# A change to a kernel

A Trainium2 kernel in Tile. Each change is traced through the code before it is run; then its result is given, and at the end why.

## The inputs

From the reference program:

~~~python
D_MODEL = 1024
BATCH = 1
SEQ = 1024
DEPTH = 1
GRID_W = 64
CTX_LEN = 256
N_MOD = 9
D_FF = 2816
MLA_HEADS = 12
QK_NOPE = 64
QK_ROPE = 32
V_HEAD = 64
Q_RANK = 256
KV_RANK = 128
MLA_WIDTH = MLA_HEADS * V_HEAD
SSM_GROUPS = 16
SSM_CH = 16
SSM_WIDTH = SSM_GROUPS * SSM_CH
SSM_STATE = 64
D_MIX = MLA_WIDTH + SSM_WIDTH
D_IN = Q_RANK + KV_RANK + QK_ROPE + SSM_WIDTH
ROPE_BASE = 10000.0
ATTN_SCALE = (QK_NOPE + QK_ROPE) ** -0.5
Q_BLOCK = 128
EPS = 1e-6
DT_MIN = 1e-3
DT_MAX = 1e-1
kernel_name = "hymba_mla_s5_macaron_dit"
_first_inputs = setup_inputs
_narrow_inputs = setup_inputs
~~~

The reference program's inputs, by name, type and shape:

~~~text
x: float32 [1, 1024, 1024]
c: float32 [1, 1024]
ctx: float32 [1, 256, 1024]
c_ctx: float32 [1024]
w_mod: float32 [1, 1024, 9216]
b_mod: float32 [1, 9216]
g_ffn1: float32 [1, 1024]
w_gu1: float32 [1, 1024, 5632]
w_down1: float32 [1, 2816, 1024]
g_mix: float32 [1, 1024]
w_in: float32 [1, 1024, 672]
g_cq: float32 [1, 256]
w_uq: float32 [1, 256, 1152]
g_ckv: float32 [1, 128]
w_ukv: float32 [1, 128, 1536]
lam_re: float32 [1, 2, 16, 64]
lam_im: float32 [1, 2, 16, 64]
log_dt: float32 [1, 2, 16]
b_re: float32 [1, 2, 16, 64, 16]
b_im: float32 [1, 2, 16, 64, 16]
c_re: float32 [1, 2, 16, 16, 64]
c_im: float32 [1, 2, 16, 16, 64]
d_skip: float32 [1, 256]
w_glu: float32 [1, 256, 512]
g_mla_out: float32 [1, 768]
g_ssm_out: float32 [1, 256]
w_out: float32 [1, 1024, 1024]
g_ffn2: float32 [1, 1024]
w_gu2: float32 [1, 1024, 5632]
w_down2: float32 [1, 2816, 1024]
g_final: float32 [1024]
~~~

## The kernel

This version passes the check below. Parts that the changes do not touch are left out, as marked.

~~~python
from contextlib import ExitStack
import numpy as np
import concourse.bass as bass
from concourse import mybir
F32 = mybir.dt.float32
F32R = mybir.dt.float32r
I32 = mybir.dt.int32
AF = mybir.ActivationFunctionType
ALU = mybir.AluOpType
AX = mybir.AxisListType
PSUM = bass.MemoryType.PSUM
DRAM = bass.MemoryType.DRAM
MUL, ADD, SUB, POW = ALU.mult, ALU.add, ALU.subtract, ALU.pow
D = 1024
KT = 8
# ... lines 16 to 22 left out
NKEY = NT * 128
G = 16
CH = 16
LCH = 8
NSEQ = 160
ROW = 2 * 2 * NSEQ + 2 * 2 * 128 + 2 * 2 * 128 + 128
O_T, O_E, O_C, O_K = 0, 4 * NSEQ, 4 * NSEQ + 512, 4 * NSEQ + 1024
MAGIC = 12582912.0
GC = 2
LAG = 3
PLAN = "s10bamsspscMs as1ss0bmpcMss s1s0bamspcsMs a10bsmsspcMss".split()
PVLAG = 2
XNP = (1, 3, 5)
# ... lines 36 to 42 stand in the diff
    def __init__(self, tc, a, out, dbg=None):
        self.tc, self.nc, self.a, self.out = tc, tc.nc, a, out
        self.dbg = dbg or {}
    def pool(self, st, name, bufs=1, space=None, side=None):
        kw = {}
        if space is not None:
            kw["space"] = space
        if side is not None:
            kw["side"] = side
        return st.enter_context(self.tc.tile_pool(name=name, bufs=bufs, reuse_waits="tile", **kw))
    def tt(self, out, a, b, op, eng=None):
        (eng or self.nc.vector).tensor_tensor(out=out, in0=a, in1=b, op=op)
    def ts(self, out, a, s1, op0, s2=None, op1=None, eng=None):
        kw = {} if op1 is None else {"op1": op1}
        (eng or self.nc.vector).tensor_scalar(out=out, in0=a, scalar1=s1, scalar2=s2, op0=op0, **kw)
    def stt(self, out, a, s, b, op0, op1):
        self.nc.vector.scalar_tensor_tensor(out=out, in0=a, scalar=s, in1=b, op0=op0, op1=op1)
# ... lines 60 to 64 left out
    def build(self):
        with self.tc.manual_schedule(), ExitStack() as st:
            self.cst = self.pool(st, "cst")
            self.dram = st.enter_context(self.tc.tile_pool(name="dram", bufs=1, space=DRAM))
            self.small = self.pool(st, "small", bufs=4)
            ap = self.pool(st, "acc")
            self.flat = ap.tile([128, NT * D], F32, name="acc")
            self.acc = [self.flat[:, t * D:(t + 1) * D] for t in range(NT)]
# ... lines 73 to 76 left out
            with ExitStack() as sp:
                self.ps = self.pool(sp, "ps", bufs=4, space=PSUM)
# ... lines 79 to 83 left out
            with ExitStack() as sp:
                self.ps = self.pool(sp, "ps2", bufs=4, space=PSUM)
                self.mix_out_ffn2(sbig)
    def kb(self, lo, hi):
        return self.big[:, lo * 256:hi * 256]
    def bank(self, tag, name):
        return self.ps.tile([128, 512], F32, tag=tag, name=name)
    def setup(self):
        nc, c, a = self.nc, self.cst, self.a
        cc = c.tile([128, KT, 2], F32, name="cc")
        nc.scalar.dma_start(cc, a["cc"])
        self.ident = c.tile([128, 128], F32, name="ident")
        nc.scalar.dma_start(self.ident, a["ident"])
        self.gcol = c.tile([128, 3, KT], F32, name="gcol")
        nc.scalar.dma_start(self.gcol, a["gcol"])
        self.bcol = c.tile([128, 9, KT], F32, name="bcol")
# ... lines 100 to 102 left out
        self.ones = c.tile([128, 128], F32, name="ones")
        nc.vector.memset(self.ones, 1.0)
# ... lines 105 to 107 left out
        self.neg1 = c.tile([128, 1], F32, name="neg1")
        nc.vector.memset(self.neg1, -1.0)
        self.sc = c.tile([128, KT, 2], F32, name="sc")
        nc.scalar.activation(out=self.sc, in_=cc, func=AF.Silu)
        self.r8 = c.tile([128, 32], F32, name="r8")
        d = self.dram
# ... lines 114 to 120 stand in the diff
        self.late = []
        self.mod = {}
    def adaln_first(self, pool):
        nc = self.nc
        wm = {}
        for s in range(2):
            self.mod[0, s] = tuple(self.cst.tile([128, KT], F32, name=f"mod0{x}{s}") for x in "ab")
        def fetch(k):
            wm[k] = pool.tile([128, KT, 2, 128], F32, tag="wm0", name="wm0")
            nc.sync.dma_start(wm[k], self.a["w_mod0"][k])
        row = {}
        def mod_row(k):
            t = self.bank("dn", "adr")
            w = wm.pop(k)
            for kt in range(KT):
                nc.tensor.matmul(t[0:2, 0:256], lhsT=self.sc[:, kt, :], rhs=w[:, kt].rearrange("p c n -> p (c n)"),
                                 start=(kt == 0), stop=(kt == KT - 1))
            row[k] = pool.tile([2, 256], F32, tag="adrow", name="adrow", bufs=2)
            nc.vector.tensor_copy(row[k], t[0:2, 0:256])
        def mod_col(k):
            t, x = self.bank("dn", "adt"), row.pop(k)
            for c in range(2):
                nc.tensor.transpose(t[:, 2 * c:2 * c + 2], x[:, c * 128:(c + 1) * 128], self.ident[0:2, 0:2])
            m = self.small.tile([128, 2, 2], F32, tag="m0", name="m0")
            self.tt(m, t[:, 0:4].rearrange("p (c s) -> p c s", c=2),
                    self.bcol[:, 0:2, k:k + 1].to_broadcast([128, 2, 2]), ADD)
            for s in range(2):
                a, b = (v[:, k:k + 1] for v in self.mod[0, s])
                self.ts(a, m[:, 1, s:s + 1], 1.0, ADD, self.gcol[:, 0, k:k + 1], MUL)
                nc.vector.tensor_copy(b, m[:, 0, s:s + 1])
        return fetch, mod_row, mod_col
    def set_mod(self, which, s, shift, scale):
        av = self.cst.tile([128, KT], F32, name=f"ma{which}{s}")
        self.stt(av, scale, 1.0, self.gcol[:, which, :], ADD, MUL)
# ... lines 155 to 161 stand in the diff
                c, kt = jobs[i]
# ... lines 163 to 200 stand in the diff
                if kt == 0:
                    self.ts(accs[s], wr[i], self.sc[:, kt, s:s + 1], MUL)
# ... lines 203 to 219 stand in the diff
    def s5_pre(self, st):
        nc, a = self.nc, self.a
        V, Q = nc.vector, nc.gpsimd
        keep = self.pool(st, "s5keep")
        sgn = keep.tile([128, 1], F32, name="sgn")
        nc.sync.dma_start(sgn, a["sgn"])
        dsk = keep.tile([128, G], F32, name="dsk")
        nc.sync.dma_start(dsk, a["dskip"])
# ... lines 228 to 235 stand in the diff
            pool = self.pool(s0, "s5small")
            n = [0]
            def sm(tag=None, w=2):
                n[0] += 1
                t = pool.tile([128, w, 32], F32, name=f"q{n[0]}", tag=tag or f"q{n[0]}")
                return t
            par = pool.tile([128, 3, 32], F32, name="par")
            nc.sync.dma_start(par, a["s5par"])
            def exp_parts(x, w, em=False):
                k, t, r, q, s = sm("e0", w), sm("e1", w), sm("e2", w), sm("e3", w), sm(None, w)
                self.ts(k, x, 1.4426950408889634, MUL, MAGIC, ADD)
                self.ts(k, k, MAGIC, SUB)
                self.stt(r, k, -0.693359375, x, MUL, ADD)
                self.stt(r, k, 2.12194440054690583e-4, r, MUL, ADD)
# ... lines 250 to 263 left out
                self.stt(e, ki.bitcast(F32), 1.0, t, SUB, ADD)
# ... lines 265 to 267 left out
            dt, _ = yield from exp_parts(ld, 1)
# ... lines 269 to 279 left out
            mg, em = yield from exp_parts(x, 2, True)
            mag, em1 = mg[:, 0], em[:, 0]
            V.tensor_copy(self.r8, mg[:, 1])
# ... lines 283 to 305 left out
            for _ in range(2):
                t = sm("e0")
                self.tt(t, s, v, MUL)
                self.tt(t, s, t, SUB)
# ... lines 310 to 316 left out
            V.memset(pw[:, 0, 0, :], 1.0)
            V.memset(pw[:, 1, 0, :], 0.0)
            self.tt(pw[:, 0, 1, :], mag, cs[:, 0], MUL)
            self.tt(pw[:, 1, 1, :], mag, s[:, 0], MUL)
            am1, den, t, t1 = (sm(None, 1)[:, 0] for _ in range(4))
            ai = pw[:, 1, 1, :]
            self.tt(am1, v[:, 0], mag, MUL)
            self.tt(am1, em1, am1, SUB)
# ... lines 325 to 327 left out
            V.reciprocal(out=den, in_=den)
            yield 2.5
            self.tt(fr, am1, lr, MUL)
            self.tt(t, ai, li, MUL)
            self.tt(fr, fr, t, ADD)
            self.tt(fr, fr, den, MUL)
            self.tt(fi, ai, lr, MUL)
            self.tt(t, am1, li, MUL)
            self.tt(fi, fi, t, SUB)
            self.tt(fi, fi, den, MUL)
            yield 2.0
            for k in range(2, 9):
                self.tt(t, pw[:, 0, k - 1, :], pw[:, 0, 1, :], MUL)
                self.tt(t1, pw[:, 1, k - 1, :], pw[:, 1, 1, :], MUL)
                self.tt(pw[:, 0, k, :], t, t1, SUB)
                self.tt(t, pw[:, 0, k - 1, :], pw[:, 1, 1, :], MUL)
                self.tt(t1, pw[:, 1, k - 1, :], pw[:, 0, 1, :], MUL)
                self.tt(pw[:, 1, k, :], t, t1, ADD)
                yield 1.3
# ... lines 347 to 372 stand in the diff
                    src = dv(pw)[:, :, i, d]
                    self.copy_p(dv(pwC)[:, :, i if d == 0 else 8 - i, d], src)
# ... lines 375 to 410 stand in the diff
                    return p[:, r, :, gq].rearrange("p t g -> p g t")[:, :, :, None].to_broadcast([128, GC, nt, CH])
# ... lines 412 to 502 stand in the diff
    def rot(self, TA, TB, c, s, wc, ws, co, so):
        self.tt(TA, c, wc, MUL)
        self.tt(TB, s, ws, MUL)
        self.tt(co, TA, TB, SUB)
        self.tt(TA, c, ws, MUL)
        self.tt(TB, s, wc, MUL)
        self.tt(so, TA, TB, ADD)
    def rstd(self, ss, n, tag):
        w = ss.shape[-1]
# ... lines 512 to 514 left out
        self.tt(r, v, self.half[:, 0:1].to_broadcast([128, w]), POW, self.nc.gpsimd)
# ... lines 516 to 520 left out
    def norm_tiles(self, xs, junk, tag):
# ... lines 522 to 525 left out
        r = self.rstd(ss, D, tag)
# ... lines 527 to 529 left out
    def modT(self, xs, kt, which, s, tag, hT, tmp):
# ... lines 531 to 533 left out
        t = self.bank(tag, "tp")
        for i, x in enumerate(xs):
            nc.tensor.transpose(t[:, i * 128:(i + 1) * 128], x[:, kt * 128:(kt + 1) * 128], self.ident)
        av, bv = (v[:, kt:kt + 1] for v in self.mod[which, s])
        nc.scalar.activation(out=hH[:, kt, :], in_=t[:, :n], func=AF.Identity, scale=av, bias=bv)
        hf = tmp()
        if kt % 2:
            self.ts(hf[:, :n], t[:, :n], av, MUL, bv, ADD)
        else:
            nc.scalar.activation(out=hf[:, :n], in_=t[:, :n], func=AF.Identity, scale=av, bias=bv)
        self.tt(hL[:, kt, :], hf[:, :n], hH[:, kt, :].bitcast(F32), SUB, nc.gpsimd if kt % 2 else None)
    def split(self, raw, H, L, eng=None):
        self.nc.scalar.activation(out=H, in_=raw, func=AF.Copy)
        self.tt(L, raw, H.bitcast(F32), SUB, eng)
# ... lines 548 to 552 left out
    def defer(self, slots, fn, bank=True):
        self.late.append([slots, fn, bank])
    def side(self, banks=True):
        late, self.late = self.late, []
# ... lines 557 to 563 left out
        self.held = self.held and any(e[1] is self.held for e in self.late) and self.held
# ... lines 565 to 577 left out
    def ffn(self, blocks, hT, w_gu, w_dn, acc, P, hook=None, side=None, at=None, preload=None, keep=False, joint=False, start=None, pairs=0):
# ... lines 579 to 582 left out
        def load(f, which):
# ... lines 584 to 588 left out
            sets = [(par, r, dp if which == 2 else wp)]
            if which == 2 and "gates" in P:
                sets = []
                for i, (g, pool) in enumerate(P["gates"]):
                    t = r if i == len(P["gates"]) - 1 else P["raw"].tile([128, 1024], F32, tag="raw", name="wg")
# ... lines 594 to 658 left out
        for f in range(NF):
# ... lines 660 to 703 left out
            last = [(f - 1, prev), (f, act)] if joint else [(f, act)]
# ... lines 705 to 709 left out
    def ffn1_mix_in(self, srow):
        nc, a, acc = self.nc, self.a, self.acc
# ... lines 712 to 718 left out
        W = []
        raws = []
        def win(pool, n):
            raws.append(pool.tile([128, 672], F32, name=f"winr{len(raws)}"))
            for _ in range(n):
                k = len(W)
                W.append(tuple(pool.tile([128, 672], F32R, name=f"win{x}{k}") for x in "HL"))
# ... lines 726 to 729 left out
        with ExitStack() as sact:
            actp = self.pool(sact, "act")
            with ExitStack() as sw:
                P = {"act": actp, "wd": actp, "sg": self.pool(sw, "sg"), "nsg": 2, "w": self.pool(sw, "w"),
# ... lines 734 to 738 left out
                fetch, mod_row, mod_col = self.adaln_first(wmp)
# ... lines 740 to 799 left out
                def at(f, phase):
# ... lines 801 to 826 left out
                    elif f == NF - 1 and phase == 0:
# ... lines 828 to 830 left out
            win(self.pool(swin, "winB", side="right"), KT - 2)
            R, SS = {}, {}
            def post(t, cs, p):
                self.tt(acc[t][:, cs], p, acc[t][:, cs], ADD)
            def xnorm(t):
                if t in XNP:
                    self.ts(acc[t], acc[t], R[t], MUL, 1.0, MUL, nc.gpsimd)
                else:
                    self.ts(acc[t], acc[t], R[t], MUL)
# ... lines 840 to 847 left out
            for i, t in enumerate(order):
# ... lines 849 to 853 left out
                if i:
                    R[order[i - 1]] = self.rstd(SS[order[i - 1]], D, "m")
                if 2 + i < KT:
# ... lines 857 to 862 left out
            R[order[-1]] = self.rstd(SS[order[-1]], D, "m")
            for t in order[-XLAG:]:
                xnorm(t)
        self.row = [self.pool(srow, f"row{i}").tile([128, NKEY], F32, name=f"row{i}") for i in range(4)]
# ... lines 867 to 871 left out
    def hf(self, pool):
        return lambda: pool.tile([128, 512], F32, tag="hf", name="hf")
    def u_at(self, g):
        return self.acc[(8, 9, 0, 1)[g // 4]][:, 512 + (g % 4) * 128:640 + (g % 4) * 128]
    def uc_at(self, g):
# ... lines 877 to 883 stand in the diff
        self.ckvT = [whole(0, 5), whole(5, 10)]
        self.ropeq = acc[6:8]
        self.kT = [[[whole(b + 5 * (2 * par + hl), b + 5 * (2 * par + hl) + 5) for hl in range(2)] for par in range(2)]
                   for b in (16, 56)]
        self.cqT = [whole(36, 44).rearrange("p (k c) -> p k c", k=2), whole(48, 56).rearrange("p (k c) -> p k c", k=2)]
# ... lines 889 to 893 left out
        def w_in(t, pre=None):
# ... lines 895 to 897 left out
            ts = slice((t - t0) * 128, (t - t0 + 1) * 128)
            hH, hL = hT[b]
            p, p2 = self.bank("dn", "wi"), self.bank("dn", "wi2")
            for kt in range(KT):
                H, L = W[kt]
                for A, B, f0, f1 in ((hH, H, kt == 0, False), (hH, L, False, False), (hL, H, False, kt == KT - 1)):
# ... lines 904 to 907 left out
            nc.scalar.copy(acc[t][:, c0:416], p[:, c0:416])
# ... lines 909 to 923 left out
            self.tt(r[:, 0:w], v[:, 0:w], self.half[:, 0:1].to_broadcast([128, w]), POW, nc.gpsimd)
            RL[t] = r
        def latents(t):
            r = RL.pop(t)
# ... lines 928 to 982 left out
        for par, rows in ((0, slice(64, 128)), (1, slice(0, 64))):
            for hl in range(2):
                self.copy_p(self.kT[1][par][hl][rows], self.kT[0][par][hl][rows].bitcast(F32))
    def attn_pools(self, st):
# ... lines 987 to 989 left out
        self.V, self.Q, self.nv = {}, {}, 0
# ... lines 991 to 1019 left out
        def k_proj(j):
            H, L = yield from weights("wk", a["w_uk"][j], [128], [self.gsm[:, 2:3]], 1)
            for t0, n in XB:
# ... lines 1023 to 1025 left out
                for par in range(2):
                    rows = slice(par * 64, par * 64 + 64)
# ... lines 1028 to 1031 left out
        def v_proj(u):
            H, L = yield from weights("wv", a["w_uv"][u], [256], [self.gsm[:, 2:3]], 1)
            self.V[u] = []
            for t in range(0, NT, 2):
                p = self.proj_bank()
                for i in range(2):
                    ks = slice((t + i) * 128, (t + i + 1) * 128)
                    self.mm3(p[:, i * 256:(i + 1) * 256], ckvT[0][:, ks], ckvT[1][:, ks], H, L, True, True)
                pv = p.rearrange("p (t h c) -> p t h c", t=2, h=4)
                v = self.vring[self.nv % 7].rearrange("p (t h c) -> p t h c", t=2, h=4)
                self.nv += 1
                self.V[u].append(v)
                nc.scalar.copy(v[:, :, :, 0:64], pv)
                self.tt(v[:, :, :, 64:128], pv, v[:, :, :, 0:64].bitcast(F32), SUB)
                yield
        self.q_proj, self.k_proj, self.v_proj = q_proj, k_proj, v_proj
    def prep_steps(self, n):
        while self.prep and n:
            if next(self.prep[0], "end") == "end":
                self.prep.pop(0)
            else:
                n -= 1
    def s5_main(self, sattn):
        nc, a = self.nc, self.a
        self.proj_bank = lambda: self.bank("gu", "proj")
        first = [self.k_proj(0), self.q_proj(0), self.v_proj(0)]
        for g in first:
            next(g)
        with ExitStack() as st:
            gp = self.pool(st, "gelu", side="right")
            wg, raw = [], []
            for k in range(2):
                wg.append(tuple(gp.tile([128, 512], F32R, name=f"wg{x}{k}") for x in "HL"))
                raw.append(gp.tile([128, 512], F32, tag="gt", name="wgr", bufs=2))
# ... lines 1066 to 1068 left out
            with ExitStack() as s1:
                self.s5_scan(s1, gp, first, list(zip(raw, wg)))
            vp = self.pool(sattn, "av")
            self.vring = [self.kb(o, o + 4) for o in (10, 44, 76)] + [vp.tile([128, 1024], F32R, name=f"v{i}") for i in range(4)]
            with ExitStack() as s1:
                self.s5_glu(s1, wg, first[2:])
    def z_at(self, s):
        return self.acc[(8, 9, 0, 1)[s // 2]][:, (s % 2) * 256:(s % 2) * 256 + 256]
    def s5_scan(self, st, gp, first, wg):
        nc, acc = self.nc, self.acc
        ckp = self.pool(st, "s5ck")
        wk = self.pool(st, "s5w", bufs=2)
        U, E, X, CK = {}, {}, {}, {}
        tab = lambda g, d: self.row[g % 4][:, O_T + d * 2 * NSEQ:O_T + (d + 1) * 2 * NSEQ].rearrange(
            "p (r n) -> p r n", r=2)
        pc = self.bank("gu", "pc")
        for g in range(G):
            nc.tensor.transpose(pc[:, g * 32:(g + 1) * 32], self.uc_at(g), self.ident[0:32, 0:32])
        Uc = gp.tile([128, 512], F32, name="Uc")
        nc.scalar.copy(Uc, pc)
        self.prep = first[:2]
# ... lines 1090 to 1096 stand in the diff
            U[g] = wk.tile([128, 192], F32, tag="U", name="U", bufs=3)
            nc.scalar.copy(U[g][:, 32:160], pu[:, 0:128])
            for o in (0, 160):
                nc.scalar.copy(U[g][:, o:o + 32], Uc[:, g * 32:(g + 1) * 32])
        def stage_e(g):
            e = wk.tile([128, 2, NSEQ], F32, tag="e", name="e")
            m = wk.tile([128, 2, 2, NSEQ], F32, tag="m", name="m")
            for d in range(2):
                pe = self.bank("dn", "pe")
                for i in range(2):
                    w = self.row[g % 4][:, O_E + d * 256 + i * 128:O_E + d * 256 + (i + 1) * 128]
                    nc.tensor.matmul(pe[:, i * NSEQ:(i + 1) * NSEQ], lhsT=w, rhs=U[g][:, 32 * d:32 * d + NSEQ],
                                     start=True, stop=True)
                self.tt(m[:, d], pe[:, 0:2 * NSEQ].rearrange("p (r n) -> p r n", r=2), tab(g, d), MUL)
            self.tt(e, m[:, :, 0], m[:, :, 1], ADD, nc.gpsimd)
            E[g] = e
        def stage_x(g):
            e = E.pop(g)
            xt = wk.tile([128, 2, NSEQ], F32, tag="xt", name="xt")
            X[g] = wk.tile([128, 2, 2, 128], F32, tag="X", name="X")
            for d in range(2):
                q = (g // GC) * 2 * GC + d * GC + g % GC
                v = (lambda t: t[:, d]) if d == 0 else (lambda t: t[:, d, ::-1])
                nc.vector.tensor_tensor_scan(out=v(xt), data0=self.r8[:, q:q + 1].to_broadcast([128, NSEQ]),
                                             data1=v(e), initial=0.0, op0=MUL, op1=ADD)
                o = 31 if d == 0 else 1
                self.tt(X[g][:, d], tab(g, d)[:, :, o:o + 128],
                        xt[:, d, None, o:o + 128].to_broadcast([128, 2, 128]), MUL, nc.gpsimd)
            self.s5_fetch(g + 4)
        def stage_y(g):
            t = CK.pop(g)
            py = self.bank("gu", "py")
            nc.tensor.matmul(py[:, 0:128], lhsT=U[g][:, 32:160], rhs=t[:, O_K - O_C:], start=True, stop=False)
            for d in range(2):
                for i in range(2):
                    o = d * 256 + i * 128
                    nc.tensor.matmul(py[:, 0:128], lhsT=X[g][:, d, i], rhs=t[:, o:o + 128],
                                     start=False, stop=(d == 1 and i == 1))
            nc.scalar.copy(self.u_at(g), py[:, 0:128])
            ck(g + 2)
        GT = {}
        def gelu(q, part):
            y = acc[(8, 9, 0, 1)[q]][:, 512:1024]
            if part == 0:
                GT[q] = gp.tile([128, 512], F32, tag="gt", name="gt", bufs=2)
# ... lines 1142 to 1144 left out
                nc.scalar.activation(out=GT[q], in_=GT[q], func=AF.Tanh, scale=0.7978845608028654)
# ... lines 1146 to 1209 left out
    def attention(self, sattn):
        nc, a, acc = self.nc, self.a, self.acc
        Q, V = self.Q, self.V
        self.sq, os, ot = acc[0], acc[8], acc[9]
        P = self.row + [self.flat[:, D + i * NKEY:D + (i + 1) * NKEY] for i in range(4)]
        nc.gpsimd.memset(self.sq, 0.0)
        with sattn, ExitStack() as s1:
# ... lines 1217 to 1220 left out
            P.append(self.pool(s1, "p8").tile([128, NKEY], F32, name="p8"))
# ... lines 1222 to 1266 left out
            def pv(gr, kt):
                h = gr // 2
                if kt == 0:
                    O[gr] = ppv.tile([128, 512], F32, tag="o", name="o")
                o = O[gr]
                H, L = PT.pop((gr, kt))
                v = V[h // 4][kt // 2][:, kt % 2, h % 4, :]
                nc.tensor.matmul(o, lhsT=v, rhs=H, start=(kt == 0), stop=False)
                nc.tensor.matmul(o, lhsT=v, rhs=L, start=False, stop=(kt == NT - 1))
                if kt == NT - 1:
                    par, half = h % 2, gr % 2
                    mine = slice(par * 64, par * 64 + 64)
                    other = slice(64 - par * 64, 128 - par * 64)
                    cs = slice(half * 512, half * 512 + 512)
                    t, t2 = ot[:, 0:512], ot[:, 512:1024]
                    nc.scalar.copy(t[mine], o[other])
                    nc.scalar.copy(os[mine, cs], o[mine])
                    self.tt(os[mine, cs], os[mine, cs], t[mine], ADD, nc.gpsimd)
                    self.tt(t2[mine], os[mine, cs], os[mine, cs], MUL, nc.gpsimd)
                    self.tt(self.sq[mine, cs], self.sq[mine, cs], t2[mine], ADD, nc.gpsimd)
                    if gr % 4 == 3:
                        nc.sync.dma_start(self.d_o[h // 2], os)
# ... lines 1289 to 1368 left out
        for kt in range(6):
# ... lines 1370 to 1392 left out
    def o_load(self, pool, hb, k, bufs=1):
# ... lines 1394 to 1396 left out
    def mix_out_ffn2(self, sbig):
        nc, a, acc = self.nc, self.a, self.acc
        B2 = [(0, 4), (4, 4)]
        with ExitStack() as st:
# ... lines 1401 to 1403 left out
            P = {"w": w2}
            xp = self.pool(st, "xn", bufs=4)
            with ExitStack() as s1:
# ... lines 1407 to 1435 left out
                PS, R, XN = {}, {}, {}
# ... lines 1437 to 1461 left out
                def evac(t):
                    ps = PS.pop(t)
# ... lines 1464 to 1479 left out
                def fetch(hb):
                    if hb < NX // 2:
                        z_load(hb)
                        RO[hb] = [self.o_load(sm, hb, k, 6) for k in range(6)]
# ... lines 1484 to 1503 left out
                for t in range(2, NX):
                    if t in (2, 4):
                        which = t // 2 - 1
                        wr = sm.tile([128, D], F32, tag="wor", name="w2r")
# ... lines 1508 to 1520 left out
                hT.append(tuple(hB.tile([128, KT, 512], F32R, name=f"h{x}1") for x in "HL"))
# ... lines 1522 to 1538 left out
            S = {}
            def post(t, cs, p):
                self.tt(acc[t][:, cs], p, acc[t][:, cs], ADD)
            def final(t):
                R = self.rstd(S.pop(t), D, "n")
# ... lines 1544 to 1555 left out
def layouts(inp):
# ... lines 1557 to 1562 left out
    col = lambda v: v.reshape(-1, 128).T
# ... lines 1564 to 1592 left out
    sc = f(96 ** -0.5)
    cT, sT = (t.reshape(1024, 16).T * sc for t in (cos, sin))
    one = np.full((64, 1024), sc, f)
    rot = np.concatenate([cT, cT, -sT, sT], axis=0)
# ... lines 1597 to 1629 left out
~~~

## The check

Each version is built for the chip and then run in the instruction-level simulator with its race detector on. The run must end, and the outputs must be finite and agree with the reference within bounds. A version can fail by a data race, a semaphore race, a deadlock, NaN or inf, wrong values, a read of memory that it has not written, or a refusal by the build. The simulator fills memory that was never written with NaN and refuses most reads of bytes that still belong to an earlier tile. Tile gives a tile its slot at its first write; tiles of one tag take their slots in the order in which the code first writes them, while other ready work may be reordered; a deadlock over slots is found when the kernel is built. The race detector takes semaphore waits and drains, with what follows from them, as order. Queue order serves between TensorE's matmuls and transposes, except in the row-tile case below; on another engine it does not order a compute instruction's write after an earlier compute instruction's read, whatever the distance. It also counts as data races, when nothing orders them, two engines on one PSUM bank and 32-partition quadrant, reads included; two matmuls from different row tiles of one tiling mode into one bank and quadrant; and two Pool instructions in which different Q7 cores both read or both write the same 16 partitions, the cores being counted from each operand's start partition. A wait on an engine's compute instruction covers its earlier compute instructions. Most reads of SBUF or PSUM bytes last written under another tensor's name are refused, padding included.

## Change 1, to the kernel above

~~~diff
--- before.py
+++ after.py
@@ -36,7 +36,7 @@
 XLAG = 2
 TLAG = 6
 XB = [(0, 4), (4, 4), (8, 2)]
-GURATE, DNRATE = 1.1, 1.0
+GURATE, DNRATE = 0.9, 0.8
 SCRATCH = 512
 PADR = 288
 class Kernel:
@@ -114,7 +114,7 @@
         self.d_gate = {k: d.tile([1, D], F32, name=f"d_gate{k[0]}{k[1]}") for k in ((2, 0), (2, 1), (5, 0), (8, 0))}
         self.d_x1 = [d.tile([128, D], F32, name=f"d_x1_{t}") for t in range(NX)]
         self.d_o = [d.tile([128, NX * 128], F32, name=f"d_o{k}") for k in range(6)]
-        self.d_s5 = [d.tile([128, ROW], F32, name=f"d_s5_{g}") for g in range(G)]
+        self.d_s5 = [d.tile([128, GC, ROW], F32, name=f"d_s5_{c}") for c in range(G // GC)]
         self.rs = c.tile([128, NX], F32, name="rs")
         self.d_z = d.tile([128, NX * 256], F32, name="d_z")
         self.d_uc = d.tile([256, 256], F32, name="d_uc")
@@ -155,7 +155,7 @@
         self.mod[which, s] = (av, shift)
     def adaln_rest(self, pool):
         nc = self.nc
-        wr = {}
+        wr, cols = {}, {}
         jobs = [(c, kt) for c in range(2, 9) for kt in range(KT)]
         def fetch(i):
             if i < len(jobs):
@@ -163,38 +163,39 @@
                 w = pool.tile([128, D], F32, tag="wmr", name="wmr", bufs=3)
                 nc.sync.dma_start(w, self.a["w_mod"][kt * 128:(kt + 1) * 128, c * D:(c + 1) * D])
                 wr[i] = w
-        for i in range(3):
-            fetch(i)
-        cols = {}
-        def extract(chunk, s, p):
-            if chunk in (2, 5, 8):
-                g = grow.pop((chunk, s))
-                for h in range(2):
-                    hs = slice(h * 512, (h + 1) * 512)
-                    self.tt(g[:, hs], p[h][0:1, :], g[:, hs], ADD)
-                if chunk != 5:
-                    nc.scalar.activation(out=g, in_=g, func=AF.Copy, scale=0.5)
-                nc.scalar.dma_start(self.d_gate[chunk, s], g)
-                return
+        def reduce(chunk, s, acc):
+            row = chunk in (2, 5, 8)
+            m = pool.tile([1, D] if row else [128, D], F32, tag="adm", name="adm")
+            for h in range(2):
+                p, hs = self.bank("dn", "adp"), slice(h * 512, (h + 1) * 512)
+                nc.tensor.matmul(p, lhsT=self.ones, rhs=acc[:, hs], start=True, stop=True)
+                nc.scalar.copy(m[:, hs], p[0:1, :] if row else p)
+            self.defer(2, lambda: (gates if row else extract)(chunk, s, m), False)
+        def gates(chunk, s, m):
+            g = pool.tile([1, D], F32, tag="adg", name="adg")
+            nc.scalar.dma_start(g, self.a["b_mod"][:, chunk * D:(chunk + 1) * D])
+            self.defer(4, lambda: gates2(chunk, s, m, g), False)
+        def gates2(chunk, s, m, g):
+            self.tt(g, m, g, ADD)
+            if chunk != 5:
+                self.ts(g, g, 0.5, MUL)
+            self.defer(2, lambda: nc.scalar.dma_start(self.d_gate[chunk, s], g), False)
+        def extract(chunk, s, m):
             c = self.cst.tile([128, KT], F32, name=f"col{chunk}{s}")
-            for h in range(2):
-                m = pool.tile([128, 4, 128], F32, tag="adm", name="adm", bufs=2)
-                self.tt(m, p[h].rearrange("p (k f) -> p k f", k=4),
-                        self.ident[:, None, :].to_broadcast([128, 4, 128]), MUL)
-                nc.vector.tensor_reduce(out=c[:, 4 * h:4 * h + 4], in_=m, axis=AX.X, op=ADD)
+            v = m.rearrange("p (k f) -> p k f", k=KT)
+            self.tt(v, v, self.ident[:, None, :].to_broadcast([128, KT, 128]), MUL)
+            nc.vector.tensor_reduce(out=c, in_=v, axis=AX.X, op=ADD)
             self.tt(c, c, self.bcol[:, chunk, :], ADD)
             cols[chunk, s] = c
             if chunk in (4, 7):
                 self.set_mod(1 if chunk == 4 else 2, s, cols[chunk - 1, s], c)
-        def reduce(chunk, s, acc):
-            p = [self.bank("dn", "adp") for _ in range(2)]
-            for h in range(2):
-                nc.tensor.matmul(p[h], lhsT=self.ones, rhs=acc[:, h * 512:(h + 1) * 512], start=True, stop=True)
-            self.defer(0, lambda: extract(chunk, s, p), False)
-        accs, grow = None, {}
+        fetch(0)
+        fetch(1)
+        accs = None
         for i, (chunk, kt) in enumerate(jobs):
             sets = (0, 1) if chunk <= 4 else (0,)
             yield 1.4 * len(sets)
+            fetch(i + 2)
             if kt == 0:
                 accs = [pool.tile([128, D], F32, tag=f"ad{s}", name=f"ad{s}") for s in sets]
             for s in sets:
@@ -203,17 +204,12 @@
                 else:
                     self.stt(accs[s], wr[i], self.sc[:, kt, s:s + 1], accs[s], MUL, ADD)
             wr.pop(i)
-            fetch(i + 3)
-            if kt == 4 and chunk in (2, 5, 8):
-                for s in sets:
-                    grow[chunk, s] = pool.tile([1, D], F32, tag="adm", name="grow", bufs=2)
-                    nc.scalar.dma_start(grow[chunk, s], self.a["b_mod"][:, chunk * D:(chunk + 1) * D])
             if kt == KT - 1:
                 for s in sets:
                     fn = lambda chunk=chunk, s=s, acc=accs[s]: reduce(chunk, s, acc)
-                    self.defer(1, fn)
+                    self.defer(2 + s, fn)
                 self.held = fn
-                yield 4.0
+                yield 2.5 * len(sets)
         while self.late:
             self.held = self.late[-1][1]
             yield 0.0
@@ -228,8 +224,11 @@
         fr = keep.tile([128, 32], F32, name="fr")
         fi = keep.tile([128, 32], F32, name="fi")
         NB = 8
-        base = keep.tile([128, 2, 32, NB], F32, name="base")
-        lev = keep.tile([128, 5, 2, 32], F32, name="lev")
+        NI = NSEQ // NB
+        low = keep.tile([128, 2, G, NB], F32, name="low")
+        high = keep.tile([128, 2, G, NI], F32, name="high")
+        mask = keep.tile([128, CH], F32, name="mask")
+        V.tensor_reduce(out=mask, in_=self.ident.rearrange("p (s j) -> p j s", j=CH), axis=AX.X, op=ADD)
         pwB = keep.tile([128, 2, 8, 32], F32, name="pwB")
         pwC = keep.tile([128, 2, 9, 32], F32, name="pwC")
         with ExitStack() as s0:
@@ -347,26 +346,33 @@
             wc, ws = sm(None, 1)[:, 0], sm(None, 1)[:, 0]
             V.tensor_copy(wc, cs[:, 1])
             V.tensor_copy(ws, s[:, 1])
-            V.memset(base[:, 0, :, 0:1], 1.0)
-            V.memset(base[:, 1, :, 0:1], 0.0)
-            TA = pool.tile([128, 32, 4], F32, name="bTA")
-            TB = pool.tile([128, 32, 4], F32, name="bTB")
-            m, li_ = 1, 0
-            while m < NSEQ:
-                if m < NB:
-                    self.rot(TA[:, :, 0:m], TB[:, :, 0:m], base[:, 0, :, 0:m], base[:, 1, :, 0:m],
-                             wc[:, :, None].to_broadcast([128, 32, m]), ws[:, :, None].to_broadcast([128, 32, m]),
-                             base[:, 0, :, m:2 * m], base[:, 1, :, m:2 * m])
-                else:
-                    V.tensor_copy(lev[:, li_, 0], wc)
-                    V.tensor_copy(lev[:, li_, 1], ws)
-                    li_ += 1
-                self.tt(t, ws, ws, MUL)
-                self.tt(ws, ws, wc, MUL)
-                self.ts(ws, ws, 2.0, MUL)
-                self.ts(wc, t, -2.0, MUL, 1.0, ADD)
-                m *= 2
-                yield 2.0
+            TA = pool.tile([128, 32, NB], F32, name="bTA")
+            TB = pool.tile([128, 32, NB], F32, name="bTB")
+            for dst, n in ((low, NB), (high, NI)):
+                full = pool.tile([128, 2, 32, n], F32, name=f"full{n}")
+                V.memset(full[:, 0, :, 0:1], 1.0)
+                V.memset(full[:, 1, :, 0:1], 0.0)
+                m = 1
+                while m < n:
+                    k = min(m, n - m)
+                    self.rot(TA[:, :, 0:k], TB[:, :, 0:k], full[:, 0, :, 0:k], full[:, 1, :, 0:k],
+                             wc[:, :, None].to_broadcast([128, 32, k]), ws[:, :, None].to_broadcast([128, 32, k]),
+                             full[:, 0, :, m:m + k], full[:, 1, :, m:m + k])
+                    yield 1.0 + 0.25 * k
+                    self.tt(t, ws, ws, MUL)
+                    self.tt(ws, ws, wc, MUL)
+                    self.ts(ws, ws, 2.0, MUL)
+                    self.ts(wc, t, -2.0, MUL, 1.0, ADD)
+                    m *= 2
+                    yield 0.5
+                for r in range(2):
+                    src = full[:, r].rearrange("p (c d g) n -> p d g c n", d=2, g=GC)
+                    out = dst[:, r].rearrange("p (c d) n -> p d c n", d=2)
+                    for h in range(GC):
+                        ps = slice(64 * h, 64 * h + 64)
+                        V.tensor_copy(out[ps, 0], src[ps, 0, h])
+                        V.tensor_copy(out[ps, 1], src[ps, 1, h, :, ::-1])
+                        yield 0.7
             dv = lambda x: x.rearrange("p r t (c d g) -> p r t d c g", d=2, g=GC)
             for i in range(9):
                 for d in range(2):
@@ -375,36 +381,54 @@
                     if i < 8:
                         self.copy_p(dv(pwB)[:, :, 7 - i if d == 0 else i, d], src)
         pool = self.pool(st, "s5chunk")
-        def buf(tag, size, *dims):
-            t = pool.tile([128, size], F32, tag=tag, name=tag)
+        def buf(tag, size, *dims, bufs=1):
+            t = pool.tile([128, size], F32, tag=tag, name=tag, bufs=bufs)
             k = int(np.prod(dims))
             names = "abc"[:len(dims)]
             return t[:, 0:k].rearrange("p (" + " ".join(names) + ") -> p " + " ".join(names), **dict(zip(names, dims)))
-        last = None
+        def fetch(c):
+            if c < G // GC:
+                bcs[c] = pool.tile([128, 4, 2 * GC, CH], F32, tag="bc", name="bc", bufs=2)
+                nc.sync.dma_start(bcs[c], a["s5bc"][:, :, c * 2 * GC:(c + 1) * 2 * GC, :])
+        bcs, last = {}, None
+        fetch(0)
         for c in range(G // GC):
-            mk = []
+            dst, bc = self.d_s5[c], bcs.pop(c)
+            q8 = slice(c * 2 * GC, (c + 1) * 2 * GC)
+            bS, bW, C1, C2 = (bc[:, i] for i in range(4))
+            b8 = lambda x: x[:, q8, None].to_broadcast([128, 2 * GC, CH])
+            B1 = pool.tile([128, 2 * GC, CH], F32, tag="B1", name="B1")
+            B2 = pool.tile([128, 2 * GC, CH], F32, tag="B2", name="B2")
+            tb = pool.tile([128, 2 * GC, CH], F32, tag="tb", name="tb")
+            if last:
+                self.held = last if any(e[1] is last for e in self.late) else None
+                yield 0.0
+            self.ts(bW, bW, sgn, MUL)
+            self.tt(B1, bS, b8(fr), MUL)
+            self.tt(tb, bW, b8(fi), MUL)
+            self.tt(B1, B1, tb, ADD)
+            yield 0.8
+            self.tt(B2, bW, b8(fr), MUL)
+            self.tt(tb, bS, b8(fi), MUL)
+            self.tt(B2, B2, tb, SUB)
+            yield 0.6
+            self.ts(C1, C1, sgn, MUL, -1.0, MUL)
+            self.ts(C2, C2, -1.0, MUL)
+            yield 0.4
+            T = pool.tile([128, 2, 2, NI, NB], F32, tag="T", name="T")
+            TA, TB = (buf(x, 2 * NSEQ, 2, NI, NB) for x in ("o1a", "o2a"))
+            gd = slice(c * 2, c * 2 + 2)
+            hi = lambda r: high[:, r, gd, :, None].to_broadcast([128, 2, NI, NB])
+            lo = lambda r: low[:, r, gd, None, :].to_broadcast([128, 2, NI, NB])
+            for r, (x, y), op in ((0, (0, 1), SUB), (1, (1, 0), ADD)):
+                self.tt(TA, hi(0), lo(x), MUL)
+                yield 0.6
+                self.tt(TB, hi(1), lo(y), MUL)
+                yield 0.6
+                self.tt(T[:, :, r], TA, TB, op)
+                yield 0.6
+            Rs = []
             for d in range(2):
-                if d == 0:
-                    bc = pool.tile([128, 4, 2 * GC, CH], F32, tag="bc", name="bc")
-                    nc.sync.dma_start(bc, a["s5bc"][:, :, c * 2 * GC:(c + 1) * 2 * GC, :])
-                    q8 = slice(c * 2 * GC, (c + 1) * 2 * GC)
-                    bS, bW, C1, C2 = (bc[:, i] for i in range(4))
-                    b8 = lambda x: x[:, q8, None].to_broadcast([128, 2 * GC, CH])
-                    B1 = pool.tile([128, 2 * GC, CH], F32, tag="B1", name="B1")
-                    B2 = pool.tile([128, 2 * GC, CH], F32, tag="B2", name="B2")
-                    tb = pool.tile([128, 2 * GC, CH], F32, tag="tb", name="tb")
-                    yield 0.5
-                    self.ts(bW, bW, sgn, MUL)
-                    self.tt(B1, bS, b8(fr), MUL)
-                    self.tt(tb, bW, b8(fi), MUL)
-                    self.tt(B1, B1, tb, ADD)
-                    self.tt(B2, bW, b8(fr), MUL)
-                    yield 1.5
-                    self.tt(tb, bS, b8(fi), MUL)
-                    self.tt(B2, B2, tb, SUB)
-                    self.ts(C1, C1, sgn, MUL, -1.0, MUL)
-                    self.ts(C2, C2, -1.0, MUL)
-                    yield 1.5
                 gq = slice((c * 2 + d) * GC, (c * 2 + d + 1) * GC)
                 gl = slice(d * GC, (d + 1) * GC)
                 def pv(p, r, nt):
@@ -412,91 +436,78 @@
                 def bv(x, nt):
                     return x[:, gl, None, :].to_broadcast([128, GC, nt, CH])
                 def cross(nt, p, X, Y, first, second, tag, e):
-                    ta = buf("ta" + tag, GC * 9 * CH, GC, nt, CH)
-                    o1 = buf("o1" + tag, GC * 9 * CH, GC, nt, CH)
-                    o2 = buf("o2" + tag, GC * 9 * CH, GC, nt, CH)
-                    c = 0.7 if e is V else 0.0
-                    self.tt(o1, pv(p, 0, nt), bv(X, nt), MUL, e)
-                    yield c
-                    self.tt(ta, pv(p, 1, nt), bv(Y, nt), MUL, e)
-                    yield c
-                    self.tt(o1, o1, ta, ADD, e)
-                    yield c
-                    self.tt(o2, pv(p, first[0], nt), bv(first[1], nt), MUL, e)
-                    yield c
-                    self.tt(ta, pv(p, second[0], nt), bv(second[1], nt), MUL, e)
-                    yield c
-                    self.tt(o2, o2, ta, SUB, e)
-                    yield c
-                    return o1, o2
-                T = pool.tile([128, 2, GC, NSEQ], F32, tag="T", name="T", bufs=2)
-                TA = buf("TA", GC * 64, GC, 64)
-                TB = buf("TB", GC * 64, GC, 64)
-                col = (lambda lo, hi: slice(lo, hi)) if d == 0 else (lambda lo, hi: slice(NSEQ - hi, NSEQ - lo))
-                bsrc = base[:, :, gq, :]
-                for r in range(2):
-                    V.tensor_copy(T[:, r, :, col(0, NB)], bsrc[:, r] if d == 0 else bsrc[:, r, :, ::-1])
-                yield 0.6
-                for l in range(5):
-                    m = NB << l
-                    ln = min(m, NSEQ - m)
-                    bb = lambda x: x[:, gq, None].to_broadcast([128, GC, ln])
-                    self.rot(TA[:, :, 0:ln], TB[:, :, 0:ln], T[:, 0, :, col(0, ln)], T[:, 1, :, col(0, ln)],
-                             bb(lev[:, l, 0]), bb(lev[:, l, 1]), T[:, 0, :, col(m, m + ln)], T[:, 1, :, col(m, m + ln)])
-                    yield 1.4 + 0.01 * ln
+                    size = 2 * NSEQ if tag == "a" else GC * nt * CH
+                    bufs = 1 if tag == "a" else 2
+                    ta = buf("ta" + tag, GC * nt * CH, GC, nt, CH)
+                    o1 = buf("o1" + tag, size, GC, nt, CH, bufs=bufs)
+                    o2 = buf("o2" + tag, size, GC, nt, CH, bufs=bufs)
+                    ops = [lambda: self.tt(o1, pv(p, 0, nt), bv(X, nt), MUL, e),
+                           lambda: self.tt(ta, pv(p, 1, nt), bv(Y, nt), MUL, e),
+                           lambda: self.tt(o1, o1, ta, ADD, e),
+                           lambda: self.tt(o2, pv(p, first[0], nt), bv(first[1], nt), MUL, e),
+                           lambda: self.tt(ta, pv(p, second[0], nt), bv(second[1], nt), MUL, e),
+                           lambda: self.tt(o2, o2, ta, SUB, e)]
+                    return ops, o1, o2
                 if last:
                     self.held = last if any(e[1] is last for e in self.late) else None
                     yield 0.0
-                M1, M2 = yield from cross(9, pwC, C1, C2, (0, C2), (1, C1), "m", Q)
-                AB, AB2 = yield from cross(8, pwB, B1, B2, (1, B1), (0, B2), "a", V)
+                mops, M1, M2 = cross(9, pwC, C1, C2, (0, C2), (1, C1), "m", Q)
+                aops, AB, AB2 = cross(8, pwB, B1, B2, (1, B1), (0, B2), "a", V)
+                for x, y in zip(mops, aops):
+                    x()
+                    y()
+                    yield 1.0
                 rep = buf("rep", GC * 128, GC, 8, CH)
                 V.tensor_copy(rep, bv(B1, 8))
                 yield 0.6
-                def finish(c=c, d=d, M1=M1, M2=M2, AB=AB, AB2=AB2, rep=rep, T=T, mk=mk):
+                if d == 0:
+                    fetch(c + 1)
+                def finish(d=d, dst=dst, M1=M1, M2=M2, AB=AB, AB2=AB2, rep=rep, T=T, Rs=Rs, c=c):
                     p = self.bank("dn", "s5p")
                     for g in range(GC):
                         for i, X in enumerate((AB, AB2)):
                             nc.tensor.transpose(p[:, g * 256 + i * 128:g * 256 + i * 128 + 128],
                                                 X[:, g].rearrange("p t c -> p (t c)"), self.ident)
+                    me = pool.tile([128, GC, 256], F32, tag="me", name="me")
+                    nc.scalar.copy(me.rearrange("p g n -> p (g n)"), p)
                     pk = self.bank("dn", "s5k")
                     for g in range(GC):
                         nc.tensor.matmul(pk[:, g * 128:(g + 1) * 128], lhsT=rep[:, g].rearrange("p t c -> p (t c)"),
                                          rhs=M1[:, g, d:d + 8].rearrange("p t c -> p (t c)"), start=True, stop=True)
+                    R = pool.tile([128, GC, 128], F32, tag=f"R{d}", name=f"R{d}")
+                    nc.scalar.copy(R.rearrange("p g n -> p (g n)"), pk[:, 0:GC * 128])
+                    Rs.append(R)
                     o = 1 - d
-                    for g in range(GC):
-                        dst = self.d_s5[c * GC + g]
-                        nc.scalar.dma_start(
-                            dst[:, O_T + d * 2 * NSEQ:O_T + (d + 1) * 2 * NSEQ].rearrange("p (r n) -> p r n", r=2),
-                            T[:, :, g])
+                    def store():
+                        if d == 0:
+                            for g in range(GC):
+                                for h in range(2):
+                                    nc.scalar.dma_start(
+                                        dst[64 * h:64 * h + 64, g, O_T:O_T + 4 * NSEQ],
+                                        T[64 * g:64 * g + 64].rearrange("p d r i j -> p (d r i j)"))
                         for i, X in enumerate((M1, M2)):
-                            nc.scalar.dma_start(dst[:, O_C + d * 256 + i * 128:O_C + d * 256 + (i + 1) * 128],
-                                                X[:, g, o:o + 8].rearrange("p t c -> p (t c)"))
-                    R = pool.tile([128, GC, 128], F32, tag="R", name="R")
-                    nc.scalar.copy(R.rearrange("p g n -> p (g n)"), pk[:, 0:GC * 128])
-                    me = pool.tile([128, GC, 256], F32, tag="me", name="me")
-                    nc.scalar.copy(me.rearrange("p g n -> p (g n)"), p)
-                    for g in range(GC):
-                        nc.scalar.dma_start(self.d_s5[c * GC + g][:, O_E + d * 256:O_E + d * 256 + 256], me[:, g])
-                    K = pool.tile([128, GC, 128], F32, tag=f"K{d}", name=f"K{d}", bufs=2 - d)
-                    Q.memset(K, 0.0)
-                    for s in range(8):
-                        rows = slice(16 * s, 16 * s + 16)
-                        if d == 0:
-                            nc.scalar.dma_start(K[rows, :, 16 * s:128], R[rows, :, 0:128 - 16 * s])
-                        else:
-                            nc.scalar.dma_start(K[rows, :, 0:16 * s + 16], R[rows, :, 16 * (7 - s):128])
-                    mk.append(K)
-                self.defer(2, finish)
+                            nc.scalar.dma_start(dst[:, :, O_C + d * 256 + i * 128:O_C + d * 256 + (i + 1) * 128],
+                                                X[:, :, o:o + 8].rearrange("p g t c -> p g (t c)"))
+                        nc.scalar.dma_start(dst[:, :, O_E + d * 256:O_E + d * 256 + 256], me)
+                    def diagonal():
+                        R0, R1 = Rs
+                        self.tt(R0[:, :, 0:CH], R0[:, :, 0:CH], R1[:, :, 112:128], ADD)
+                        for g in range(GC):
+                            q = c * GC + g
+                            self.stt(R0[:, g, 0:CH], mask, dsk[:, q:q + 1], R0[:, g, 0:CH], MUL, ADD)
+                    def store_k():
+                        R0, R1 = Rs
+                        for s in range(8):
+                            rows = slice(16 * s, 16 * s + 16)
+                            nc.scalar.dma_start(dst[rows, :, O_K + 16 * s:O_K + 128], R0[rows, :, 0:128 - 16 * s])
+                            if s:
+                                nc.scalar.dma_start(dst[rows, :, O_K:O_K + 16 * s], R1[rows, :, 16 * (7 - s):112])
+                    self.defer(1, store, False)
+                    if d:
+                        self.defer(2, diagonal, False)
+                        self.defer(5, store_k, False)
+                self.defer(3, finish)
                 last = finish
-            def fin2(c=c, mk=mk):
-                self.tt(mk[0], mk[0], mk[1], ADD, Q)
-                for g in range(GC):
-                    q = c * GC + g
-                    di = pool.tile([128, 128], F32, tag="di", name="di")
-                    self.ts(di, self.ident, dsk[:, q:q + 1], MUL, 1.0, MUL, Q)
-                    self.tt(mk[0][:, g], mk[0][:, g], di, ADD, Q)
-                    nc.scalar.dma_start(self.d_s5[q][:, O_K:O_K + 128], mk[0][:, g])
-            self.defer(4, fin2)
         while self.late:
             self.held = self.late[-1][1]
             yield 0.0
@@ -877,7 +888,7 @@
         return self.acc[2 + g // 4][0:32, 512 + (g % 4) * 128:640 + (g % 4) * 128]
     def s5_fetch(self, g):
         if g < G:
-            self.nc.sync.dma_start(self.row[g % 4][:, 0:O_C], self.d_s5[g][:, 0:O_C])
+            self.nc.sync.dma_start(self.row[g % 4][:, 0:O_C], self.d_s5[g // GC][:, g % GC, 0:O_C])
     def mix_in(self, W, hT, trans, tmp):
         nc, a, acc = self.nc, self.a, self.acc
         whole = lambda lo, hi: self.kb(lo, hi)
@@ -1090,7 +1101,7 @@
         def ck(g):
             if g < G:
                 CK[g] = ckp.tile([128, ROW - O_C], F32, tag="ck", name="ck", bufs=2)
-                nc.sync.dma_start(CK[g], self.d_s5[g][:, O_C:])
+                nc.sync.dma_start(CK[g], self.d_s5[g // GC][:, g % GC, O_C:])
         def stage_u(g):
             pu = self.bank("gu", "pu")
             nc.tensor.transpose(pu[:, 0:128], self.u_at(g), self.ident)
~~~

### Trace

1. The hunks in the diff's order.
 - GURATE and DNRATE fall to 0.9 and 0.8, which only changes pacing.
 - `d_s5` becomes 8 DRAM tiles [128, 2, 1792]. ROW = 640+512+512+128 = 1792, O_E = 640, O_C = 1152, O_K = 1664.
 - `adaln_rest`: `extract` and `reduce` are rewritten, and `gates` and `gates2` are new. Tag `adm` loses `bufs=2`, tag `adg` is new, reductions are deferred `2 + s`, and `fetch` runs two ahead.
 - `s5_pre` keep pool: `low`, `high` and `mask` replace `base` and `lev`.
 - `s5small`: `full8`, `full20`, larger TA and TB.
 - `s5chunk`: bc has 2 buffers, T is packed by group halves, and K is built through `Rs`, `diagonal` and `store_k`.
 - `s5_fetch` and `ck` index `d_s5[g // GC][:, g % GC]`.

2. Rotation tables. The low loop runs m = 1, 2, 4 with NB = 8. `wc, ws` are doubled three times, so they stand at 8 angles when the high loop begins. The high loop has n = 20: m = 1, 2, 4, 8, 16 with k = 1, 2, 4, 8, 4. TA and TB have width 8, so k = 8 just fits. Entry i of `high` is angle 8i and T[i, j] is angle 8i+j. For d = 1 both are reversed, which gives position (19-i)*8 + (7-j) = 159-(8i+j), the same as the old `col`. The values are right.

3. Packing of T. `out[ps, 0] = src[ps, 0, h]` puts group h's values on partitions 64h..64h+63, and `store` writes `T[64 * g:64 * g + 64]` to both halves of `dst`. This needs the parameters to be equal on the two partition halves. The layout of `s5par` is left out; with 64 states on 128 lanes and `sgn` separating the halves, nothing printed contradicts it. The run per group is 2*2*160 = 640 elements in order (d r i j), which matches `tab`.

4. K. `mask[p, j]` sums ident[p, 16s+j] over s, so it is 1 where p % 16 == j. For rows 16s the block R0[:, 0:16] lands at columns 16s, and R1[112:128] is what the old code placed there. `store_k` writes 128-16s columns from R0 and 16s columns from R1[16(7-s):112]: s = 0 gives 128 and 0, s = 3 gives 80 and 48, s = 7 gives 16 and 112. Every column is written once, and `diagonal` (2) precedes `store_k` (5).

5. Space in s5chunk. Before: 22528 bytes. After: T 2560, bc 2048, B1/B2/tb 768, tam 1152, taa 1024, o1m/o2m 4608, o1a/o2a 2560, rep 1024, me 2048, R 2048, in all 19840. It shrinks. s5small grows by 8192 bytes, but it closes before s5chunk opens; its other tiles are partly left out, so its total cannot be formed.

6. Slots in s5chunk. Could next-chunk T, `me` or R0 be written before the deferred stores of this chunk? The next `T` write comes after the hold on `last`. T's only store is queued by the d = 0 `finish` with delay 1, and the d = 1 `finish` comes later by at least its own delay of 3. `me` for d = 1 is likewise behind the d = 0 store. R0 of the next chunk follows roughly 12 units of yields plus 3 slots, against 5 for `store_k`. These orders hold.

7. adaln_rest, chunk 2. `sets = (0, 1) if chunk <= 4`, so chunk 2 has both s, as the d_gate keys (2, 0) and (2, 1) confirm. At kt = 7, `self.defer(2 + s, fn)` queues reduce(s=0) at 2 and reduce(s=1) at 3. The body of `side` is partly left out; the natural reading is that the number counts slots.
 - Slot 2: reduce(0) writes m0 by `nc.scalar.copy(m[:, hs], ...)` and defers gates(0) by 2.
 - Slot 3: reduce(1) writes m1, same tag `adm`.
 - Slot 4: gates(0) issues `nc.scalar.dma_start(g, ...)` for g0.
 - Slot 5: gates(1) issues the load of g1.
 - Slot 8: gates2(0) runs `self.tt(g, m, g, ADD)`, the last read of m0.
 - Slot 9: gates2(1).
 - Slot 10: g0 is stored by `nc.scalar.dma_start(self.d_gate...)`.

8. How many slots have `adm` and `adg`? Neither call gives `bufs`. The helper `pool` defaults to 1, and the old code wrote `bufs=2` on `adm` and 3 on `wmr`, which would be odd under a default of 2. The pool's own creation line is left out, but ad0 and ad1 are guarded by `held`, as single buffers would be. So one slot each is the supported reading.

9. Does some line order m1 behind m0's last read? `self.held = fn` stops only the generator, and only until reduce(1) has run; it does not hold reduce(1) for gates2(0). `adm` at reduce(1) therefore needs the slot of m0, whose release depends on gates2(0). That addition needs g0, whose load is issued on the scalar queue after m1's copy on the same queue. The kernel runs inside `self.tc.manual_schedule()`, where the code's order stands per engine. The skill's PSUM page calls ScalarE's queue strict FIFO, so the copy of m1 at its head keeps the g0 load from issuing: copy m1 -> release m0 -> gates2(0) -> g0 load -> behind copy m1. That is a cycle.

10. `adg` makes a second one. The load of g1 (slot 5) needs g0's slot. The last access to g0 is the d_gate store at slot 10, issued on the same scalar queue behind that load. The queue would wait on itself. Could a delay of reduce(1) by the bank flag help? It would have to be about six slots, and nothing printed forces that. Reordering by the scheduler could dissolve both cycles, but `manual_schedule` speaks against it.

11. Column chunks 3 and 4 are milder: extract(0) reads m0 at slot 4, one slot after m1 is written. The old code gave these tiles two buffers, and its row tiles for both s lived together in them.

12. Weighing. The S5 rewrite holds in indices, order and space as far as the lines show. The deciding fault is two live tiles on one-slot tags `adm` and `adg` for chunk 2, with the release behind the waiting instruction on the scalar queue. It does not depend on data and would be found at build time as a deadlock over slots. The remaining doubt lies in the unprinted pool bufs and the body of `side`.

Verdict before the run: it deadlocks (chance of passing: 17 in 100).

### Result

The version deadlocked.

~~~text
DeadlockException: Deadlock detected!
Tile adm_1340 (needed by I-1343, InstTensorCopy from kernel.py::172) is waiting for a slot of tag 'adm' (without tag= or offset=, a tile's tag is its name) of pool 'adp' (bufs=1); all of that tag's slots are held by adm_1303.
Tile wmr_1566 (needed by I-1567, InstDMACopy from kernel.py::164) is waiting for a slot of tag 'wmr' (without tag= or offset=, a tile's tag is its name) of pool 'adp' (bufs=3); all of that tag's slots are held by wmr_1453, wmr_1486, wmr_1532.
If the tiles on a line above must be live at the same time, raise bufs= for their tag or give some of them another tag.
  line 1634, in kernel: with tile.TileContext(nc) as tc:
~~~

## Trying a fix

Steps 7 to 10 found this fault: `adm_1340` is s = 1's `m`, needed by the `nc.scalar.copy` at line 172, and `adm_1303` is s = 0's, with pool `adp` at bufs=1. The `wmr` line likely only follows from it. The same slip stands in `adg`, and step 11's column pair is mended too.

~~~diff
--- before.py
+++ after.py
@@ -164,21 +164,36 @@
                 nc.sync.dma_start(w, self.a["w_mod"][kt * 128:(kt + 1) * 128, c * D:(c + 1) * D])
                 wr[i] = w
+        rows = {}
         def reduce(chunk, s, acc):
             row = chunk in (2, 5, 8)
-            m = pool.tile([1, D] if row else [128, D], F32, tag="adm", name="adm")
+            if row and s:
+                m = rows[chunk]
+            else:
+                m = pool.tile([64, D] if row else [128, D], F32, tag="adg" if s else "adm", name="adm")
+                rows[chunk] = m
+            r = slice(32 * s, 32 * s + 1) if row else slice(0, 128)
             for h in range(2):
                 p, hs = self.bank("dn", "adp"), slice(h * 512, (h + 1) * 512)
                 nc.tensor.matmul(p, lhsT=self.ones, rhs=acc[:, hs], start=True, stop=True)
-                nc.scalar.copy(m[:, hs], p[0:1, :] if row else p)
-            self.defer(2, lambda: (gates if row else extract)(chunk, s, m), False)
-        def gates(chunk, s, m):
-            g = pool.tile([1, D], F32, tag="adg", name="adg")
-            nc.scalar.dma_start(g, self.a["b_mod"][:, chunk * D:(chunk + 1) * D])
-            self.defer(4, lambda: gates2(chunk, s, m, g), False)
-        def gates2(chunk, s, m, g):
-            self.tt(g, m, g, ADD)
-            if chunk != 5:
-                self.ts(g, g, 0.5, MUL)
-            self.defer(2, lambda: nc.scalar.dma_start(self.d_gate[chunk, s], g), False)
+                nc.scalar.copy(m[r, hs], p[r, :])
+            if not row:
+                self.defer(2, lambda: extract(chunk, s, m), False)
+            elif s or chunk != 2:
+                self.defer(2, lambda: gates(chunk, s + 1, m), False)
+        def gates(chunk, n, m):
+            g = pool.tile([64, D], F32, tag="adg", name="adg")
+            for s in range(n):
+                nc.scalar.dma_start(g[32 * s:32 * s + 1, :], self.a["b_mod"][:, chunk * D:(chunk + 1) * D])
+            self.defer(4, lambda: gates2(chunk, n, m, g), False)
+        def gates2(chunk, n, m, g):
+            for s in range(n):
+                r = slice(32 * s, 32 * s + 1)
+                self.tt(g[r, :], m[r, :], g[r, :], ADD)
+                if chunk != 5:
+                    self.ts(g[r, :], g[r, :], 0.5, MUL)
+            def store():
+                for s in range(n):
+                    nc.scalar.dma_start(self.d_gate[chunk, s], g[32 * s:32 * s + 1, :])
+            self.defer(2, store, False)
         def extract(chunk, s, m):
             c = self.cst.tile([128, KT], F32, name=f"col{chunk}{s}")
~~~

Both gate rows of chunk 2 now share one `adm` tile and one `adg` tile, on partitions 0 and 32. In chunks 3 and 4 the s = 1 tile takes `adg`, so no two tiles of one tag are live together. Each slot stays at 4096 bytes, so space does not grow. What remains is spacing between chunks, which rests on left-out pacing, and a fault in the untested S5 part that this deadlock may have hidden. Chance of passing: 66 in 100.

The patched version deadlocked.

~~~text
DeadlockException: Deadlock detected!
Tile R0_7354 (needed by I-7355, InstTensorCopy from kernel.py::493) is waiting for a slot of tag 'R0' (without tag= or offset=, a tile's tag is its name) of pool 's5chunk' (bufs=1); all of that tag's slots are held by R0_7061.
Tile o1m_7432 (needed by I-7437, InstTensorTensor from kernel.py::54) is waiting for a slot of tag 'o1m' (without tag= or offset=, a tile's tag is its name) of pool 's5chunk' (bufs=2); all of that tag's slots are held by o1m_7317, o1m_7357.
Tile T_7422 (needed by I-7427, InstTensorTensor from kernel.py::54) is waiting for a slot of tag 'T' (without tag= or offset=, a tile's tag is its name) of pool 's5chunk' (bufs=1); all of that tag's slots are held by T_7307.
If the tiles on a line above must be live at the same time, raise bufs= for their tag or give some of them another tag.
[cut]
~~~

### A second try, on top of the first

The printed lines no longer name `adm` or `adg`: that fault appears gone, and one it hid in pool `s5chunk` shows. The cut message says the R copy at line 493 needs `R0_7354` while `R0_7061` holds the one slot; `o1m` and `T` likely wait behind it. Step 6 counted about 12 units of yields before the next R0, but where the generator advances quickly only `defer(3, finish)` spaces it. After a d = 1 `finish`, the next chunk's d = 0 `finish` can then come about 3 slots later, before `defer(5, store_k, False)`. Its R copy stands on the scalar queue ahead of the stores that must free R0. The change gave R one buffer, read until `store_k`. A second buffer covers this whatever the pace; R1 has only about 6 slots against 5, so it gets one too.

~~~diff
--- before.py
+++ after.py
@@ -490,5 +490,5 @@
                         nc.tensor.matmul(pk[:, g * 128:(g + 1) * 128], lhsT=rep[:, g].rearrange("p t c -> p (t c)"),
                                          rhs=M1[:, g, d:d + 8].rearrange("p t c -> p (t c)"), start=True, stop=True)
-                    R = pool.tile([128, GC, 128], F32, tag=f"R{d}", name=f"R{d}")
+                    R = pool.tile([128, GC, 128], F32, tag=f"R{d}", name=f"R{d}", bufs=2)
                     nc.scalar.copy(R.rearrange("p g n -> p (g n)"), pk[:, 0:GC * 128])
                     Rs.append(R)
~~~

With two buffers, a tag comes back to the same slot only two chunks later. At least two more `finish` delays of 3 slots lie between, so `store_k` is emitted first. The pool grows by 2048 bytes to 21888, still under the 22528 of the old code. The other tags are stored one slot after `finish` or read before the hold ends. The remaining risk is a third hidden fault, a race or values. Chance of passing: 66 in 100.

The patched version passed the check.

The run confirms that both patches together build and pass; the patched version was not run on a chip. They cure both faults. R1's second buffer had no failing run of its own. The patches give up 2048 bytes in `s5chunk`, and s = 0's gate in chunk 2 now waits for `reduce(1)`. A shorter delay on `store_k`, still after `diagonal`, is another place. The second try's quick pacing of the generator is read from left-out lines.

## Why change 1 failed

The first message bears out the trace. The deciding rule comes from the code and the message: a tag without `bufs=` in this pool has one slot, released only after its tile's last access. Before the change `adm` had `bufs=2`, and the bias load was issued at `kt == 4`, before the reduction.

The second run shows the same rule on `R0`, which step 6 had cleared. The last reads of that tile are the DMAs in `store_k`, issued on the scalar queue five counts after the d = 1 `finish`. The next chunk's first R copy stands on that queue too. The hold on `last` covers only `finish`, not what `finish` defers, and the yields of step 6 are no bound in slots. So the copy could be issued before the stores that free its slot. Before the change the DMAs that read `R` were issued inside `finish` itself, after the copy into it, and so ahead of the next `finish` and its copy; one buffer was safe.

On a chip. The build stops while the instructions are being ordered, so no program exists and nothing reaches a chip.

The trace in hindsight. The forecast of a deadlock was right. Steps 7 to 9 decided it: the copy of m1 stands on the scalar queue ahead of the load that m0's release needs.

Step 6 failed on R0. It set about 12 units of yields plus 3 slots against 5 and concluded "These orders hold"; the second message shows that this one did not, so step 12's word that the S5 rewrite holds in order fell with it.

Step 8 guessed one slot per tag from the helper's default; the message confirms it for `adm` in pool `adp`. Step 7's reading of `side` rested on left-out lines; the result fits it. Step 10's doubt that reordering might dissolve the cycle is settled for `adm`. Its second cycle, on `adg`, is in no printed message and no run tested it alone; the same holds for step 11's concern over column chunks. The patched version changes both places.

To carry over. When a change drops a tag to one buffer or spreads a tile's life over deferred steps, follow each tile to its last access and check that neither that access nor anything it needs, earlier instructions on its in-order queues included, stands behind the first write of the next tile that takes its slot; count the deferrals at the generator's quickest pace, since yields promise no slots.
